# A change to a kernel

A Trainium2 kernel in raw Bass. Each change is traced through the code before it is run; then its result is given, and at the end why.

## The inputs

From the reference program:

~~~python
D_MODEL = 1024
BATCH = 1
SEQ = 512
DEPTH = 1
MEM_LEN = 256
H_MEM = 4
MEM_HD = 128
MEM_WIDTH = H_MEM * MEM_HD
Q_BLOCK = 128
H_MLA = 8
MLA_NOPE = 64
MLA_ROPE = 32
MLA_V = 64
Q_LORA = 384
KV_LORA = 256
ROPE_THETA = 10000.0
MLA_WIDTH = H_MLA * MLA_V
H_FOX = 8
FOX_HD = 64
FOX_WIDTH = H_FOX * FOX_HD
MIX_WIDTH = MLA_WIDTH + FOX_WIDTH
IN_SIZES = (Q_LORA, KV_LORA, MLA_ROPE, FOX_WIDTH, FOX_WIDTH, FOX_WIDTH, H_FOX)
IN_COLS = Q_LORA + KV_LORA + MLA_ROPE + 3 * FOX_WIDTH + H_FOX
D_FF = -(-(8 * D_MODEL) // (3 * 256)) * 256
EPS = 1e-6
kernel_name = "hymba_style_mla_fox_hybrid"
_drawn_inputs = setup_inputs
def setup_inputs(seed: int = 0) -> dict:
    key = jax.random.key(seed)
    ks = jax.random.split(key, 24)
    def dense(k, shape, fan_in):
        return jax.random.normal(k, shape, jnp.float32) * (fan_in ** -0.5)
    def gain(k, shape):
        return 1.0 + 0.02 * jax.random.normal(k, shape, jnp.float32)
    return {
        "x": jax.random.normal(ks[0], (BATCH, SEQ, D_MODEL), jnp.float32),
        "mem": jax.random.normal(ks[1], (BATCH, MEM_LEN, D_MODEL), jnp.float32),
        "mix_norm_g": gain(ks[2], (DEPTH, D_MODEL)),
        "w_in": dense(ks[3], (DEPTH, D_MODEL, IN_COLS), D_MODEL),
        "cq_norm_g": gain(ks[4], (DEPTH, Q_LORA)),
        "ckv_norm_g": gain(ks[5], (DEPTH, KV_LORA)),
        "w_uq": dense(ks[6], (DEPTH, Q_LORA, H_MLA * (MLA_NOPE + MLA_ROPE)), Q_LORA),
        "w_ukv": dense(ks[7], (DEPTH, KV_LORA, H_MLA * (MLA_NOPE + MLA_V)), KV_LORA),
        "forget_bias": jax.random.uniform(ks[8], (DEPTH, H_FOX), jnp.float32, 2.0, 6.0),
        "mla_out_g": gain(ks[9], (DEPTH, MLA_WIDTH)),
        "fox_out_g": gain(ks[10], (DEPTH, FOX_WIDTH)),
        "w_out": dense(ks[11], (DEPTH, MIX_WIDTH, D_MODEL), MIX_WIDTH),
        "mem_q_norm_g": gain(ks[12], (DEPTH, D_MODEL)),
        "mem_kv_norm_g": gain(ks[13], (DEPTH, D_MODEL)),
        "w_mq": dense(ks[14], (DEPTH, D_MODEL, MEM_WIDTH), D_MODEL),
        "w_mkv": dense(ks[15], (DEPTH, D_MODEL, 2 * MEM_WIDTH), D_MODEL),
        "w_mo": dense(ks[16], (DEPTH, MEM_WIDTH, D_MODEL), MEM_WIDTH),
        "ffn_norm_g": gain(ks[17], (DEPTH, D_MODEL)),
        "w_gate": dense(ks[18], (DEPTH, D_MODEL, D_FF), D_MODEL),
        "w_up": dense(ks[19], (DEPTH, D_MODEL, D_FF), D_MODEL),
        "w_down": dense(ks[20], (DEPTH, D_FF, D_MODEL), D_FF),
        "final_norm_g": gain(ks[21], (D_MODEL,)),
    }
def setup_inputs(seed=0):
    import zlib
    import numpy as np
    out = dict(_drawn_inputs(seed))
    spreads = {}
    factors = {'cq_norm_g': 5.555,
     'ckv_norm_g': 3.524,
     'mla_out_g': 5.284,
     'fox_out_g': 5.096,
     'mem_q_norm_g': 8.0,
     'mem_kv_norm_g': 8.0,
     'ffn_norm_g': 5.162,
     'final_norm_g': 2.74}
    for name, (base, spread) in spreads.items():
        noise = np.random.default_rng([zlib.crc32(name.encode()), seed]).standard_normal(out[name].shape)
        drawn = base * np.exp(spread * noise) if base else spread * noise
        out[name] = __import__('jax').numpy.asarray(drawn.astype(out[name].dtype))
    for name, factor in factors.items():
        out[name] = (out[name] * factor).astype(out[name].dtype)
    return out
~~~

## The kernel

This version passes the check below. Parts that the changes do not touch are left out, as marked.

~~~python
from contextlib import ExitStack
import numpy as np
import concourse.bass as bass
from concourse import mybir
F32 = mybir.dt.float32
F32R = mybir.dt.float32r
BF16 = mybir.dt.bfloat16
ALU = mybir.AluOpType
ACT = mybir.ActivationFunctionType
AX = mybir.AxisListType
P = 128
D = 1024
SEQ = 512
MEM = 256
NT = SEQ // P
NM = MEM // P
KD = D // P
NH = 8
HD = 64
ROPE = 32
QK = HD + ROPE
Q_LORA = 384
KV_LORA = 256
CQ, CKV = Q_LORA // P, KV_LORA // P
H_MEM = 4
MEM_HD = 128
D_FF = 2816
NF = D_FF // P
# ... lines 29 to 34 stand in the diff
FOX_SCALE = float(HD) ** -0.5
MEM_SCALE = float(MEM_HD) ** -0.5
MASKED = 1e30
P_OFF = [0, 128, 384, 768]
# ... lines 39 to 55 stand in the diff
        self.hi_turns = [0] * 8
        self.use = {}
    def add(self, key, bank, split=False):
        self.turns[bank] += 1
        if split:
            self.hi_turns[bank] += 1
        self.use[key] = (bank, self.turns[bank], self.hi_turns[bank])
def plan_banks():
    bk = Banks()
    for t in range(NT):
        for half in range(2):
# ... lines 67 to 77 left out
    def attention(heads):
        first, last = heads[0], heads[-1]
# ... lines 80 to 85 stand in the diff
            pt_turn[0] += 1
        def qkt(g):
            bk.add(("QT", g), 4, True)
# ... lines 89 to 95 stand in the diff
            scores(g, 3)
            scores(g, 2)
# ... lines 98 to 116 stand in the diff
    attention(list(range(NH)))
    bk.add(("cssq",), 7)
    bk.add(("ssq", 0), 6)
# ... lines 120 to 137 stand in the diff
        for half in range(2):
            bk.add(("h1T", t, half), (2 * t + half + 2) % 8, True)
# ... lines 140 to 153 left out
        for half in range(2):
# ... lines 155 to 162 left out
def build(nc, a, out):
    use = plan_banks()
    with ExitStack() as ctx:
# ... lines 166 to 178 left out
        ident = sb("ident", [P, P])
        ident_bf = sb("ident_bf", [P, P], BF16)
        mask_bf = sb("mask_bf", [P, P], BF16)
# ... lines 182 to 202 left out
        neg_max = sb("neg_max", [P, 2 * NH, NT])
        row_sum = sb("row_sum", [P, 2 * NH, NT])
        row_inv = sb("row_inv", [P, 2 * NH, NT])
        resid_flat = resid[:, :, :].rearrange("p t n -> p (t n)")
# ... lines 207 to 213 left out
        mem_row = resid_flat[:, 2560:3584]
# ... lines 215 to 222 left out
        def region(start, *dims):
            n = int(np.prod(dims))
            ap = arena[:, start:start + n]
            if len(dims) == 2:
                ap = ap.rearrange("p (a b) -> p a b", a=dims[0])
            return ap
        qt_hi, qt_lo, kt_hi, kt_lo = (region(i * 1024, 2, HALF) for i in range(4))
# ... lines 230 to 232 left out
        vf_hi, vf_lo = region(14336, NT, HALF), region(16384, NT, HALF)
# ... lines 234 to 240 stand in the diff
        mp_hi, mp_lo = region(18432, 4, HALF), region(20480, 4, HALF)
        mo_hi, mo_lo = region(14336, H_MEM, HALF), region(16384, H_MEM, HALF)
        ht_hi, ht_lo = region(0, NF, HALF), region(NF * HALF, NF, HALF)
        bank = [ctx.enter_context(nc.psum_tensor(f"bank{i}", [P, HALF], F32)) for i in range(8)]
        bank_full = [sem(f"bank_full{i}") for i in range(8)]
        bank_hi = [sem(f"bank_hi{i}") for i in range(8)]
        bank_free = [sem(f"bank_free{i}") for i in range(8)]
# ... lines 248 to 251 left out
        mem_loaded = [sem(f"mem_loaded{m}") for m in range(NM)]
# ... lines 253 to 261 left out
        xn_ready = sem("xn_ready")
# ... lines 263 to 266 left out
        max_ready = sem("max_ready")
        exp_done = sem("exp_done")
        inv_ready = sem("inv_ready")
# ... lines 270 to 276 left out
        silu_done = sem("silu_done")
        h_done = sem("h_done")
        h_hi_done = sem("h_hi_done")
        h_lo_done = sem("h_lo_done")
# ... lines 281 to 307 left out
        for stage in range(4):
# ... lines 309 to 336 left out
        for stage in range(4):
# ... lines 338 to 361 left out
        N_X, N_CQ, N_CKV, N_OUT, N_MEM, N_H1, N_H2, N_H3 = 0, 4, 8, 12, 20, 22, 26, 30
        def ssq_step(col):
            return col + 1 if col < N_CQ else col - 15
        def norm_step(col):
            if col < N_CQ:
                return col + 1
# ... lines 368 to 373 stand in the diff
        @block.sync
        def _(sp):
            def load_slab(n):
                key, pieces = slabs[n]
                slot = n % RAW
                if n >= RAW:
                    sp.wait_ge(w_lo_done, n - RAW + 1)
                for kk, width, c0, c1, src in pieces:
# ... lines 382 to 385 left out
                    sp.dma_start(dst, src).then_inc(w_loaded[slot], 16)
# ... lines 387 to 434 left out
        def _(pool):
# ... lines 436 to 453 left out
            def make_rstd(col, width, dim):
                if N_CQ <= col < N_MEM:
                    b, n, _ = use[("cssq",) if col < N_OUT else ("ssq", (col - N_OUT) // 4)]
                    pool.wait_ge(bank_free[b], n)
                else:
                    pool.wait_ge(ssq_ready, ssq_step(col))
                c = slice(col, col + width)
                link(pool.tensor_scalar(msq[:, c], ssq[:, c], 1.0 / dim, EPS, ALU.mult, ALU.add))
                pool.tensor_tensor(rstd[:, c], msq[:, c], neg_half[:, 0:width], ALU.pow).then_inc(rstd_ready, 1)
            for t in range(NT):
                make_rstd(N_X + t, 1, D)
            pool.wait_ge(xn_ready, XN_X + NT)
            for t in range(2, NT):
                b, turn, _ = use[("xT", t, 1)]
                pool.wait_ge(bank_full[b], turn)
            link(pool.memset(nat[:, :], 0.0))
# ... lines 470 to 477 stand in the diff
            def add_squares(g):
# ... lines 479 to 486 left out
            def add_latent_squares(c):
                if c in (0, CQ):
                    return
                pool.wait_ge(lat_sq_ready, c + 1)
                if c > 1:
                    pool.wait_ge(lat_sq_added, 1)
                if c > CQ:
                    pool.wait_ge(lat_sq_added, 2)
                acc = lat_acc[:, 0 if c < CQ else 1, :]
                pool.tensor_tensor(acc, acc, lat_tmp, ALU.add).then_inc(lat_sq_added, 1)
# ... lines 497 to 506 stand in the diff
                            add_latent_squares(name[1])
# ... lines 508 to 521 stand in the diff
        @block.scalar
        def _(act):
            chain = [0]
            def full(key):
                b, n, _ = use[key]
                act.wait_ge(bank_full[b], n)
                return b
            def take_hi(key, dst, rows_=slice(0, P), cols=slice(0, HALF), scale=1.0, view=None):
                b = full(key)
                src = bank[b][rows_, cols]
                if view:
                    src = view(src)
                act.activation(dst, src, ACT.Copy, scale=scale).then_inc(bank_hi[b], 1)
            def summed(key):
                b, n, _ = use[key]
                act.wait_ge(bank_free[b], n)
            def split_slab(n):
# ... lines 539 to 543 left out
                    act.wait_ge(*released[n - SPLIT])
# ... lines 545 to 554 stand in the diff
            for t in range(NT):
# ... lines 556 to 578 left out
            act.activation(fl[:, :, :], fe[:, :, :], ACT.Ln, bias=1.0).then_inc(forget_l, 1)
# ... lines 580 to 582 left out
            for t in range(NT):
                b = full(("qf", t))
                act.activation(nat_q[:, t, :, 0:HD], bank[b][:, :].rearrange("p (h c) -> p h c", h=NH), ACT.Copy,
                               scale=-FOX_SCALE).then_inc(bank_free[b], 1)
            for k in range(0, KD, 2):
                eat(("kf", k))
            for t in range(NT):
                b = full(("kf", t))
                act.activation(nat_k[:, t, :, 0:HD], bank[b][:, :].rearrange("p (h c) -> p h c", h=NH),
# ... lines 592 to 603 stand in the diff
            def attention(first, last, o_hi):
                def qk_hi(g):
                    take_hi(("QT", g), qt_hi[0:QK, g % 2, :], rows_=slice(0, QK))
                    take_hi(("KT", g), kt_hi[0:QK, g % 2, :], rows_=slice(0, QK))
                def head_out(g):
# ... lines 609 to 611 left out
                    act.wait_ge(bank_full[b], n)
# ... lines 613 to 618 left out
                    act.activation(o_hi[r, pair, :], bank[b][r, :], ACT.Copy,
# ... lines 620 to 629 stand in the diff
                            return
                        c = name[1]
                        fam = 0 if c < CQ else 1
                        if c in (2, CQ + 1):
                            act.wait_ge(lat_sq_added, 1 if c == 2 else 2)
                        act.activation(lat_acc[:, fam, :] if c in (0, CQ) else lat_tmp, bank[b][:, :],
                                       ACT.Square).then_inc(lat_sq_ready, 1)
# ... lines 637 to 660 stand in the diff
            def take_ssq(fam):
                b = full(("ssq", fam))
                act.activation(ssq[:, N_OUT + 4 * fam:N_OUT + 4 * fam + 4], bank[b][:, 0:4],
                               ACT.Copy).then_inc(bank_free[b], 1)
# ... lines 665 to 667 left out
            act.activation(ssq[:, N_CQ:N_CQ + 8], bank[b][:, 0:8], ACT.Copy).then_inc(bank_free[b], 1)
# ... lines 669 to 672 left out
            for t in range(NT):
                for n in range(2):
                    b = full(("uq", t, n))
                    act.activation(nat_q[:, t, 4 * n:4 * n + 4, 0:HD],
                                   bank[b][:, 0:384].rearrange("p (h c) -> p h c", h=4)[:, :, 0:HD], ACT.Copy,
# ... lines 678 to 687 stand in the diff
                    b = full(("ukv", t, n))
                    kv = bank[b][:, :].rearrange("p (h s c) -> p h s c", h=4, s=2)
                    kv_scale = rstd[:, N_CKV + t:N_CKV + t + 1]
                    act.activation(nat_k[:, t, 4 * n:4 * n + 4, 0:HD], kv[:, :, 0, :], ACT.Copy,
# ... lines 692 to 704 stand in the diff
                if t < NM:
                    eat(("mv", 2 * t))
# ... lines 707 to 764 left out
        def _(dve):
# ... lines 766 to 770 left out
            def take_lo(key, dst, hi, rows_=slice(0, P), cols=slice(0, HALF), scale=None, view=None):
                b, n, m = use[key]
                dve.wait_ge(bank_hi[b], m)
                src = bank[b][rows_, cols]
                if view:
                    src = view(src)
                if scale is None:
                    dve.tensor_tensor(dst, src, hi.bitcast(F32), ALU.subtract).then_inc(bank_free[b], 1)
                else:
                    dve.scalar_tensor_tensor(dst, src, scale, hi.bitcast(F32), ALU.mult,
                                             ALU.subtract).then_inc(bank_free[b], 1)
# ... lines 782 to 788 left out
            def eat(key):
                if number[key] >= 1:
                    split_slab(number[key] + 1)
# ... lines 792 to 801 stand in the diff
                if t == 1:
# ... lines 803 to 835 left out
            dve.wait_ge(bank_full[b], n)
# ... lines 837 to 839 left out
            dve.tensor_copy(nat_k[:, :, :, HD + 1], cum).then_inc(bank_free[b], 1)
            for k in range(0, KD, 2):
                eat(("kf", k))
# ... lines 843 to 854 stand in the diff
            def attention(first, last, o_hi, o_lo):
                def qk_lo(g):
                    r = slice(0, QK)
                    take_lo(("QT", g), qt_lo[r, g % 2, :], qt_hi[r, g % 2, :], rows_=r)
                    take_lo(("KT", g), kt_lo[r, g % 2, :], kt_hi[r, g % 2, :], rows_=r)
                def head_out(g):
                    r = slice(HD * (g % 2), HD * (g % 2) + HD)
                    c = (g % NH) // 2
# ... lines 863 to 872 stand in the diff
                        else:
                            take_lo(name, ct_lo[:, c, :], ct_hi[:, c, :], scale=g_lat[:, c:c + 1])
                qk_lo(first)
# ... lines 876 to 901 stand in the diff
            def norm_memory(m):
                for h in range(2):
                    s = slice(h * HALF, (h + 1) * HALF)
                    norm_rows(mem_row[:, s], mem_row[:, s], N_MEM + m, g_memkv[h]).then_inc(xn_ready, 1)
            attention(0, NH - 1, of_hi, of_lo)
            b, n, _ = use[("KT", NH - 1)]
            dve.wait_ge(bank_full[b], n)
# ... lines 909 to 913 left out
            for t in range(NT):
                for n in range(2):
                    b, _, _ = use[("uq", t, n)]
                    dve.wait_ge(nope_taken, 2 * t + n + 1)
                    if t or n:
                        before, turn, _ = use[("uq", t, 0) if n else ("uq", t - 1, 1)]
                        dve.wait_ge(bank_free[before], turn)
                    src = bank[b][:, 0:384].rearrange("p (h c) -> p h c", h=4)[:, :, HD:QK]
# ... lines 922 to 926 left out
                    dve.tensor_tensor(dst[:, :, 16:32], ra[:, :, 16:32], rb[:, :, 0:16],
# ... lines 928 to 936 stand in the diff
                    s = slice(256 * n, 256 * n + 256)
                    take_lo(("ukv", t, n), vm_lo[:, t, s].rearrange("p (h c) -> p h c", h=4),
# ... lines 939 to 952 stand in the diff
                    b, n, _ = use[("out", stage, t)]
                    if stage >= 2:
                        before, turn, _ = use[("out", stage - 2, t)]
                        dve.wait_ge(bank_free[before], turn)
                    dve.wait_ge(bank_full[b], n)
                    dve.scalar_tensor_tensor(resid[:, t, s], bank[b][:, :],
                                             rstd[:, N_OUT + 4 * fam + t:N_OUT + 4 * fam + t + 1], resid[:, t, s],
                                             ALU.mult, ALU.add).then_inc(bank_free[b], 1)
# ... lines 961 to 1046 left out
        def _(pe):
            def claim(key):
                b, n, _ = use[key]
                if n > 1:
                    pe.wait_ge(bank_free[b], n - 1)
                return b
            def ready(key):
                b, n, _ = use[key]
                pe.wait_ge(bank_free[b], n)
            def product(dst, a_hi, a_lo, b_hi, b_lo, first, last):
                pe.matmul(dst, a_hi, b_hi, start=first, stop=False, skip_group_check=True)
                pe.matmul(dst, a_hi, b_lo, start=False, stop=False, skip_group_check=True)
# ... lines 1059 to 1071 stand in the diff
                for s, key in enumerate(keys):
                    slab_ready(key)
                    for t in range(NT):
                        if s == 0 and tile_ready:
                            tile_ready(t)
                        for n in range(halves):
                            okey = out_key(t, n)
                            b = claim(okey) if s == 0 else use[okey][0]
                            for k in range(per):
                                c = chunks[s * per + k]
                                ts = slice(t * P, (t + 1) * P)
                                wh, wl = split_of(key, k, n * cols, (n + 1) * cols)
                                mm = product(bank[b][:, 0:cols], lhs_hi[:, c, ts], lhs_lo[:, c, ts], wh, wl,
                                             s == 0 and k == 0, s == len(keys) - 1 and k == per - 1)
                            last = t == NT - 1 and n == halves - 1
                            if s == len(keys) - 1:
                                mm.then_inc(bank_full[b], 1)
                            elif last:
                                mm.then_inc(w_used, 1)
                    if s == 0 and after_first:
                        after_first()
# ... lines 1093 to 1131 left out
            def attention(first, last, v_hi, v_lo):
                def qk_transposes(g):
                    h = g % NH
                    for name, src in (("QT", nat_q), ("KT", nat_k)):
                        b = claim((name, g))
# ... lines 1137 to 1153 stand in the diff
                    b = claim(("PT", g, part))
# ... lines 1155 to 1159 left out
                    mm.then_inc(bank_full[b], 1)
                def values(g):
# ... lines 1162 to 1170 left out
                    mm.then_inc(bank_full[b], 1)
                plan = fitted(first // NH)
                def fit(g, slot):
# ... lines 1174 to 1179 stand in the diff
                        if name == ("mk", 0):
# ... lines 1181 to 1186 left out
                    if quarter == 3:
                        mm.then_inc(bank_full[use[name][0]], 1)
# ... lines 1189 to 1214 stand in the diff
                                   start=True, stop=True)
                return mm
            def sum_squares(fam):
                b = claim(("ssq", fam))
                pe.wait_ge(sq_added, 3 * (fam + 1))
                sum_over_features(b, 0, sq_acc).then_inc(bank_full[b], 1)
# ... lines 1221 to 1228 left out
            pe.wait_ge(lat_sq_ready, NC_LAT)
            pe.wait_ge(lat_sq_added, NC_LAT - 2)
# ... lines 1231 to 1246 stand in the diff
                    ready(("ukv", t, n))
# ... lines 1248 to 1259 stand in the diff
                    b = claim(("mv", m)) if k == 0 else use[("mv", m)][0]
# ... lines 1261 to 1266 left out
                    if k == KD - 2:
                        mm.then_inc(bank_full[b], 1)
# ... lines 1269 to 1284 left out
            for step in MEM_STEPS:
# ... lines 1286 to 1290 left out
                elif kind == "MS":
                    ready(("mq", h))
                    ready(("mk", h))
                    for u in range(2):
                        b = claim(("MS", h, u))
                        for i in range(2):
                            q = slice((2 * u + i) * P, (2 * u + i + 1) * P)
                            mm = product(bank[b][:, i * MEM:(i + 1) * MEM], mq_hi[:, h, q], mq_lo[:, h, q],
# ... lines 1299 to 1305 stand in the diff
                            c0 = (h % 2) * D + t * MEM + j * P
                            mm = pe.transpose(bank[b][:, t * P:(t + 1) * P], work_flat[:, c0:c0 + P], ident[:, :])
                        mm.then_inc(bank_full[b], 1)
# ... lines 1309 to 1337 left out
            def claim_gate(f):
                if f >= 4:
                    pe.wait_ge(silu_done, f - 3)
                    pe.wait_ge(h_done, f - 3)
# ... lines 1342 to 1344 left out
            for half in range(2):
# ... lines 1346 to 1348 left out
                for name in ("gate", "up"):
                    mm = weights_times_tokens((name, 0), range(KD), s, xt_hi, xt_lo, where=s)
                    if half:
                        mm.then_inc(bank_full[use[(name, 0)][0]], 1)
            for f in range(1, NF):
                claim_gate(f)
                for name in ("gate", "up"):
                    slab_ready((name, f))
# ... lines 1357 to 1364 stand in the diff
                    b = use[("down", t, n)][0]
                    mm = product(bank[b][:, :], ht_hi[:, k, ts], ht_lo[:, k, ts],
# ... lines 1367 to 1375 stand in the diff
                    down(k, t)
            slab_ready(("down", NF - 2))
            pe.wait_ge(h_lo_done, NF)
# ... lines 1379 to 1392 left out
    both = [np.concatenate([m, m], axis=1) for m in (cos, sin)]
# ... lines 1394 to 1409 left out
~~~

## The check

Each version is built for the chip and then run in the instruction-level simulator with its race detector on. The run must end, and the outputs must be finite and agree with the reference within bounds. A version can fail by a data race, a semaphore race, a deadlock, NaN or inf, wrong values, a read of memory that it has not written, or a refusal by the build. The simulator fills memory that was never written with NaN and refuses most reads of bytes that still belong to an earlier tile.

## Change 1, to the kernel above

~~~diff
--- before.py
+++ after.py
@@ -29,6 +29,7 @@
 HALF = 512
 EPS = 1e-6
 SLOT = 1024
+TILE_ORDER = (3, 2, 0, 1)
 RAW = 3
 SPLIT = 2
 MLA_SCALE = float(QK) ** -0.5
@@ -39,17 +40,26 @@
 P_COLS = 1280
 NC_LAT = CQ + CKV
 RF = ROPE + NH
+MEMT_SLOT = (0, 5)
+MEM_SQUARE_SLOT = 3
 SLOTS = 3
 def fitted(fam):
-    names = [("cT", c) for c in range(NC_LAT)] if fam == 0 else [("mk", h) for h in range(H_MEM)]
-    first, room = (0, 8 * SLOTS) if fam == 0 else (SLOTS, 7 * SLOTS)
-    n = 4 * len(names)
-    return {first + q * room // n: (names[q // 4], q % 4) for q in range(n)}
+    plan = {}
+    names, first = [("cT", c) for c in range(NC_LAT - 1)], 0
+    if fam == 1:
+        names, first = [("mk", h) for h in range(H_MEM)], 8 * SLOTS - 4 * H_MEM
+        for m in range(NM):
+            for half in range(2):
+                plan[MEMT_SLOT[m] + half] = (("memT", m, half), 3)
+    room, n = 8 * SLOTS - first, 4 * len(names)
+    plan.update({first + q * room // n: (names[q // 4], q % 4) for q in range(n)})
+    return plan
 C_CQ, C_CKV, C_ROPE, C_QF, C_KF, C_VF, C_F = 0, 384, 640, 672, 1184, 1696, 2208
 MEM_STEPS = ([("mq", 0), ("mq", 1), ("MS", 0), ("mq", 2), ("MPT", 0), ("MS", 1), ("mq", 3), ("MPV", 0), ("MPT", 1),
               ("MS", 2), ("MPV", 1), ("mo", 0, 0, 0), ("mo", 0, 0, 1), ("MPT", 2), ("MS", 3), ("MPV", 2),
               ("mo", 0, 0, 2), ("mo", 0, 0, 3), ("MPT", 3), ("MPV", 3)]
              + [("mo", 0, 2, t) for t in range(NT)] + [("mo", 1, k, t) for t in range(NT) for k in (0, 2)])
+OUT_BANKS = [(4, 5, 7, 0), (1, 2, 3, 6)] * 2
 class Banks:
     def __init__(self):
         self.turns = [0] * 8
@@ -80,6 +90,8 @@
         plan = fitted(first // NH)
         def scores(g, i):
             bk.add(("S", g, i), s_turn[0] % 2)
+            if i == 2:
+                bk.use[("S", g, 0)] = bk.use[("S", g, 2)]
             s_turn[0] += 1
         def transposed(g, part):
             bk.add(("PT", g, part), 2 + pt_turn[0] % 2, True)
@@ -89,7 +101,7 @@
             bk.add(("KT", g), 5, True)
         def fit(g, slot):
             name, quarter = plan.get((g - first) * SLOTS + slot, (None, 0))
-            if name and quarter == 0:
+            if name and (quarter == 0 or name[0] == "memT"):
                 bk.add(name, 7, True)
         qkt(first)
         for g in heads:
@@ -98,19 +110,22 @@
             fit(g, 0)
             if g > first + 1:
                 bk.add(("PV", g - 2), 6, True)
+            if g < last:
+                qkt(g + 1)
             if g > first:
                 transposed(g - 1, 0)
             scores(g, 1)
-            if g < last:
-                qkt(g + 1)
             fit(g, 1)
             if g > first:
                 transposed(g - 1, 1)
-            scores(g, 0)
-            if g > first:
                 transposed(g - 1, 2)
             fit(g, 2)
         bk.add(("PV", last - 1), 6, True)
+        if first == 0:
+            bk.add(("cT", NC_LAT - 1), 7, True)
+        else:
+            for t in range(NT):
+                bk.add(("out", 0, t), OUT_BANKS[0][t])
         for part in range(3):
             transposed(last, part)
         bk.add(("PV", last), 6, True)
@@ -120,18 +135,14 @@
     for t in range(NT):
         for n in range(2):
             bk.add(("uq", t, n), 2 * t + n)
-    for half in range(2):
-        bk.add(("memT", 0, half), half, True)
     for t in range(NT):
         for n in range(2):
             bk.add(("ukv", t, n), 2 * t + n, True)
-    for half in range(2):
-        bk.add(("memT", 1, half), half, True)
     attention(list(range(NH, 2 * NH)))
     bk.add(("ssq", 1), 7)
-    for stage in range(4):
+    for stage in range(1, 4):
         for t in range(NT):
-            bk.add(("out", stage, t), 4 * (stage % 2) + t)
+            bk.add(("out", stage, t), OUT_BANKS[stage][t])
     for m in range(NM):
         bk.add(("mv", m), m, True)
     for t in range(NT):
@@ -234,7 +245,7 @@
         of_hi, of_lo = region(18432, NT, HALF), region(20480, NT, HALF)
         om_hi, om_lo = vf_hi, vf_lo
         mt_hi, mt_lo = (x[:, 4:8, :].rearrange("p a (b n) -> p (a b) n", b=2) for x in (xt_hi, xt_lo))
-        mem_junk = region(6656, 1, D)[:, 0, :]
+        mem_junk = [region(start, 1, D)[:, 0, :] for start in (6656, 12288)]
         mk_hi, mk_lo = region(9216, H_MEM, MEM), region(10240, H_MEM, MEM)
         mv_hi, mv_lo = region(11264, NM, HALF), region(12288, NM, HALF)
         mq_hi, mq_lo = region(0, H_MEM, HALF), region(2048, H_MEM, HALF)
@@ -368,6 +379,8 @@
             steps = {N_CQ: 5, N_CKV: 6, N_OUT: 7, N_MEM: 8, N_MEM + 1: 9, N_OUT + 4: 10}
             return steps[col] if col in steps else col - 11
         XN_X, XN_MEM, XN_H1, XN_H2, XN_H3 = 0, 4, 8, 12, 16
+        def score_col(i):
+            return 3 * P if i == 0 else 0
         def squares_added(g):
             return 3 * (g // NH) + (g % NH) // 2
         block = ctx.enter_context(nc.Block())
@@ -470,8 +483,7 @@
             pool.memset(nat_q[:, :, :, HD + 1:HD + 2], 1.0).then_inc(nat_cleared, 1)
             pool.memset(nat_k[:, :, :, HD:HD + 1], 1.0).then_inc(nat_cleared, 1)
             def normalise(g, i):
-                n = 4 * g + (3 - i)
-                pool.wait_ge(inv_ready, n + 1)
+                pool.wait_ge(inv_ready, 3 * g + {3: 1, 2: 2, 0: 2, 1: 3}[i])
                 s = (g % 2) * P_COLS + P_OFF[i]
                 p = resid_flat[:, s:s + P * (i + 1)]
                 pool.tensor_scalar(p, p, row_inv[:, g, i:i + 1], None, ALU.mult).then_inc(probs_ready, 1)
@@ -497,10 +509,12 @@
             for fam in range(2):
                 plan = fitted(fam)
                 for g in range(fam * NH, (fam + 1) * NH):
-                    for i in (3, 2, 1, 0):
+                    for i in TILE_ORDER:
                         normalise(g, i)
                     if g > fam * NH + 1:
                         add_squares(g - 2)
+                    if fam == 1 and g == NH + (MEM_SQUARE_SLOT - 1) // SLOTS:
+                        make_rstd(N_MEM + 1, 1, D)
                     for slot in range(SLOTS):
                         name, quarter = plan.get((g % NH) * SLOTS + slot, (None, 0))
                         if fam == 0 and name and quarter == 3:
@@ -508,14 +522,14 @@
                 add_squares((fam + 1) * NH - 2)
                 add_squares((fam + 1) * NH - 1)
                 if fam == 0:
+                    add_latent_squares(NC_LAT - 1)
                     make_rstd(N_CQ, 4, Q_LORA)
                     pool.wait_ge(rstd_ready, norm_step(N_CQ))
                     link(pool.tensor_scalar(q_scale[:, :], rstd[:, N_CQ:N_CQ + 4], -MLA_SCALE, None, ALU.mult))
                     make_rstd(N_CKV, 4, KV_LORA)
                 make_rstd(N_OUT + 4 * fam, 4, HALF)
                 if fam == 0:
-                    for m in range(NM):
-                        make_rstd(N_MEM + m, 1, D)
+                    make_rstd(N_MEM, 1, D)
             for base in (N_H1, N_H2, N_H3):
                 for t in range(NT):
                     make_rstd(base + t, 1, D)
@@ -545,10 +559,12 @@
                 act.activation(w_hi[:, n % SPLIT, 0:cols], w_raw[:, n % RAW, 0:cols], ACT.Copy).then_inc(w_hi_done, 1)
             def square_rows(src, junk, col):
                 act.activation(junk, src, ACT.Square, accum_out=ssq[:, col:col + 1]).then_inc(ssq_ready, 1)
+            def take_transposed_half(name, t, half, hi):
+                take_hi((name, t, half), hi[:, 4 * half:4 * half + 4, t * P:(t + 1) * P],
+                        view=lambda s: s.rearrange("p (c n) -> p c n", c=4))
             def take_transposed(name, t, hi):
                 for half in range(2):
-                    take_hi((name, t, half), hi[:, 4 * half:4 * half + 4, t * P:(t + 1) * P],
-                            view=lambda s: s.rearrange("p (c n) -> p c n", c=4))
+                    take_transposed_half(name, t, half, hi)
             def eat(key):
                 if number[key] >= 1:
                     split_slab(number[key] + 1)
@@ -592,12 +608,13 @@
                                ACT.Copy).then_inc(bank_free[b], 1)
             def exp_scores(g, i):
                 b, n, _ = use[("S", g, i)]
-                act.wait_ge(max_ready, 4 * g + (3 - i) + 1)
+                act.wait_ge(max_ready, 4 * g + {3: 1, 2: 3, 0: 3, 1: 4}[i])
                 s = (g % 2) * P_COLS + P_OFF[i]
-                w = P * (i + 1)
-                act.activation(resid_flat[:, s:s + w], bank[b][:, 0:w], ACT.Exp, scale=-1.0,
-                               bias=neg_max[:, g, i:i + 1],
-                               accum_out=row_sum[:, g, i:i + 1]).then_inc(bank_free[b], 1)
+                w, c = P * (i + 1), score_col(i)
+                ins = act.activation(resid_flat[:, s:s + w], bank[b][:, c:c + w], ACT.Exp, scale=-1.0,
+                                     bias=neg_max[:, g, i:i + 1], accum_out=row_sum[:, g, i:i + 1])
+                if i != 2:
+                    ins.then_inc(bank_free[b], 1)
             def pt_hi_half(g, part):
                 lo, hi = ((0, 512), (512, 1024), (1024, 1280))[part]
                 take_hi(("PT", g, part), pt_hi[:, g % 2, lo:hi], cols=slice(0, hi - lo))
@@ -620,10 +637,19 @@
                                    scale=g_out[r, g // 2:g // 2 + 1]).then_inc(bank_hi[b], 1)
                 plan = fitted(first // NH)
                 def fit(g, slot):
-                    name, quarter = plan.get((g - first) * SLOTS + slot, (None, 0))
-                    if name and quarter == 0:
+                    n = (g - first) * SLOTS + slot
+                    name, quarter = plan.get(n, (None, 0))
+                    if name and name[0] == "memT":
+                        take_transposed_half(*name, mt_hi)
+                    elif name:
+                        fit_product(name, quarter)
+                    if first and n == MEM_SQUARE_SLOT:
+                        act.wait_ge(mem_loaded[1], 16)
+                        square_rows(mem_row, mem_junk[1], N_MEM + 1)
+                def fit_product(name, quarter):
+                    if quarter == 0:
                         eat(name)
-                    if name and quarter == 3:
+                    if quarter == 3:
                         b = full(name)
                         if name[0] == "mk":
                             take_hi(name, mk_hi[:, name[1], :], cols=slice(0, MEM))
@@ -637,24 +663,28 @@
                         take_hi(name, ct_hi[:, c, :], scale=g_lat[:, c:c + 1])
                 qk_hi(first)
                 for g in range(first, last + 1):
-                    exp_scores(g, 3)
-                    exp_scores(g, 2)
+                    for i in (3, 2, 0):
+                        exp_scores(g, i)
                     fit(g, 0)
                     if g > first + 1:
                         head_out(g - 2)
+                    if g < last:
+                        qk_hi(g + 1)
                     if g > first:
                         pt_hi_half(g - 1, 0)
                     exp_scores(g, 1)
-                    if g < last:
-                        qk_hi(g + 1)
                     fit(g, 1)
                     if g > first:
                         pt_hi_half(g - 1, 1)
-                    exp_scores(g, 0)
-                    if g > first:
                         pt_hi_half(g - 1, 2)
                     fit(g, 2)
                 head_out(last - 1)
+                if first == 0:
+                    for quarter in (0, 3):
+                        fit_product(("cT", NC_LAT - 1), quarter)
+                else:
+                    for k in (4, 6):
+                        eat(("out", 0, k))
                 for part in range(3):
                     pt_hi_half(last, part)
                 head_out(last)
@@ -678,10 +708,8 @@
                                    scale=q_scale[:, t:t + 1]).then_inc(nope_taken, 1)
                     if t == 1 and n == 1:
                         act.wait_ge(mem_loaded[0], 48)
-                        square_rows(mem_row, mem_junk, N_MEM)
-            eat(("ukv", 0))
-            take_transposed("memT", 0, mt_hi)
-            for k in range(1, CKV):
+                        square_rows(mem_row, mem_junk[0], N_MEM)
+            for k in range(CKV):
                 eat(("ukv", k))
             for t in range(NT):
                 for n in range(2):
@@ -692,13 +720,9 @@
                                    scale=kv_scale).then_inc(act_chain, 1)
                     act.activation(vm_hi[:, t, 256 * n:256 * n + 256].rearrange("p (h c) -> p h c", h=4),
                                    kv[:, :, 1, :], ACT.Copy, scale=kv_scale).then_inc(bank_hi[b], 1)
-                    if t == 1 and n == 1:
-                        act.wait_ge(mem_loaded[1], 16)
-                        square_rows(mem_row, mem_junk, N_MEM + 1)
-            take_transposed("memT", 1, mt_hi)
             attention(NH, 2 * NH - 1, om_hi)
             take_ssq(1)
-            for stage in range(4):
+            for stage in range(1, 4):
                 for k in (4, 6) if stage < 2 else (0, 2):
                     eat(("out", stage, k))
             for t in range(NT):
@@ -792,10 +816,12 @@
             def norm_rows(dst, src, col, gain):
                 dve.wait_ge(rstd_ready, norm_step(col))
                 return dve.scalar_tensor_tensor(dst, src, rstd[:, col:col + 1], gain, ALU.mult, ALU.mult)
+            def take_transposed_half(name, t, half, hi, lo):
+                s = (slice(None), slice(4 * half, 4 * half + 4), slice(t * P, (t + 1) * P))
+                take_lo((name, t, half), lo[s], hi[s], view=lambda x: x.rearrange("p (c n) -> p c n", c=4))
             def take_transposed(name, t, hi, lo):
                 for half in range(2):
-                    s = (slice(None), slice(4 * half, 4 * half + 4), slice(t * P, (t + 1) * P))
-                    take_lo((name, t, half), lo[s], hi[s], view=lambda x: x.rearrange("p (c n) -> p c n", c=4))
+                    take_transposed_half(name, t, half, hi, lo)
             dve.wait_ge(g_mix_loaded, 16)
             for t in range(NT):
                 norm_rows(x_rows[t], resid[:, t, :], N_X + t, g_mix).then_inc(xn_ready, 1)
@@ -843,12 +869,14 @@
             def negated_max(g, i):
                 b, n, _ = use[("S", g, i)]
                 dve.wait_ge(bank_full[b], n)
-                dve.tensor_reduce(neg_max[:, g, i:i + 1], bank[b][:, 0:P * (i + 1)], AX.X,
+                c = score_col(i)
+                dve.tensor_reduce(neg_max[:, g, i:i + 1], bank[b][:, c:c + P * (i + 1)], AX.X,
                                   ALU.min).then_inc(max_ready, 1)
             def invert(g, i):
                 b, n, _ = use[("S", g, i)]
                 dve.wait_ge(bank_free[b], n)
-                dve.reciprocal(row_inv[:, g, i:i + 1], row_sum[:, g, i:i + 1]).then_inc(inv_ready, 1)
+                c = slice(0, 3, 2) if i == 2 else slice(i, i + 1)
+                dve.reciprocal(row_inv[:, g, c], row_sum[:, g, c]).then_inc(inv_ready, 1)
             def pt_lo_half(g, part):
                 lo, hi = ((0, 512), (512, 1024), (1024, 1280))[part]
                 take_lo(("PT", g, part), pt_lo[:, g % 2, lo:hi], pt_hi[:, g % 2, lo:hi], cols=slice(0, hi - lo))
@@ -863,10 +891,18 @@
                     take_lo(("PV", g), o_lo[r, c, :], o_hi[r, c, :], rows_=r, scale=g_out[r, g // 2:g // 2 + 1])
                 plan = fitted(first // NH)
                 def fit(g, slot):
-                    name, quarter = plan.get((g - first) * SLOTS + slot, (None, 0))
-                    if name and quarter == 0:
+                    n = (g - first) * SLOTS + slot
+                    name, quarter = plan.get(n, (None, 0))
+                    if name and name[0] == "memT":
+                        take_transposed_half(*name, mt_hi, mt_lo)
+                    elif name:
+                        fit_product(name, quarter)
+                    if first and n == MEM_SQUARE_SLOT + 1:
+                        norm_memory(1)
+                def fit_product(name, quarter):
+                    if quarter == 0:
                         eat(name)
-                    if name and quarter == 3:
+                    if quarter == 3:
                         c = name[1]
                         if name[0] == "mk":
                             take_lo(name, mk_lo[:, c, :], mk_hi[:, c, :], cols=slice(0, MEM))
@@ -876,26 +912,30 @@
                 for g in range(first, last + 1):
                     negated_max(g, 3)
                     negated_max(g, 2)
+                    negated_max(g, 0)
                     invert(g, 3)
+                    invert(g, 2)
                     fit(g, 0)
                     if g > first + 1:
                         head_out(g - 2)
-                    invert(g, 2)
+                    if g < last:
+                        qk_lo(g + 1)
+                    negated_max(g, 1)
                     if g > first:
                         pt_lo_half(g - 1, 0)
-                    negated_max(g, 1)
-                    if g < last:
-                        qk_lo(g + 1)
                     invert(g, 1)
                     fit(g, 1)
                     if g > first:
                         pt_lo_half(g - 1, 1)
-                    negated_max(g, 0)
-                    if g > first:
                         pt_lo_half(g - 1, 2)
-                    invert(g, 0)
                     fit(g, 2)
                 head_out(last - 1)
+                if first == 0:
+                    for quarter in (0, 3):
+                        fit_product(("cT", NC_LAT - 1), quarter)
+                else:
+                    for k in (4, 6):
+                        eat(("out", 0, k))
                 for part in range(3):
                     pt_lo_half(last, part)
                 head_out(last)
@@ -928,9 +968,7 @@
                                       ALU.add).then_inc(bank_free[b], 1)
                     if t == 1 and n == 1:
                         norm_memory(0)
-            eat(("ukv", 0))
-            take_transposed("memT", 0, mt_hi, mt_lo)
-            for k in range(1, CKV):
+            for k in range(CKV):
                 eat(("ukv", k))
             for t in range(NT):
                 for n in range(2):
@@ -939,14 +977,12 @@
                             vm_hi[:, t, s].rearrange("p (h c) -> p h c", h=4),
                             scale=rstd[:, N_CKV + t:N_CKV + t + 1],
                             view=lambda x: x.rearrange("p (h s c) -> p h s c", h=4, s=2)[:, :, 1, :])
-                    if t == 1 and n == 1:
-                        norm_memory(1)
-            take_transposed("memT", 1, mt_hi, mt_lo)
             attention(NH, 2 * NH - 1, om_hi, om_lo)
             dve.wait_ge(x_again, 16)
             for stage in range(4):
-                for k in (4, 6) if stage < 2 else (0, 2):
-                    eat(("out", stage, k))
+                if stage:
+                    for k in (4, 6) if stage < 2 else (0, 2):
+                        eat(("out", stage, k))
                 fam, s = stage // 2, slice(HALF * (stage % 2), HALF * (stage % 2) + HALF)
                 dve.wait_ge(rstd_ready, norm_step(N_OUT + 4 * fam))
                 for t in range(NT):
@@ -1059,13 +1095,15 @@
                 return pe.matmul(dst, a_lo, b_hi, start=False, stop=last, skip_group_check=True)
             def slab_ready(key):
                 pe.wait_ge(w_lo_done, number[key] + 1)
+            def transpose_half(name, t, half, src):
+                b = claim((name, t, half))
+                for c in range(4):
+                    mm = pe.transpose(bank[b][:, c * P:(c + 1) * P],
+                                      src[:, (4 * half + c) * P:(4 * half + c + 1) * P], ident[:, :])
+                mm.then_inc(bank_full[b], 1)
             def transpose_rows(name, t, src):
                 for half in range(2):
-                    b = claim((name, t, half))
-                    for c in range(4):
-                        mm = pe.transpose(bank[b][:, c * P:(c + 1) * P],
-                                          src[:, (4 * half + c) * P:(4 * half + c + 1) * P], ident[:, :])
-                    mm.then_inc(bank_full[b], 1)
+                    transpose_half(name, t, half, src)
             def tokens_times_weights(keys, out_key, lhs_hi, lhs_lo, cols, chunks, halves=1, tile_ready=None,
                                      after_first=None):
                 per = slabs[number[keys[0]]][1][0][0]
@@ -1137,17 +1175,20 @@
                         for t in range(NT):
                             mm = pe.transpose(bank[b][0:QK, t * P:(t + 1) * P], src[:, t, h, :], ident[:, :])
                         mm.then_inc(bank_full[b], 1)
-                def scores(g, i):
-                    b = claim(("S", g, i))
-                    if i == 3:
+                def scores(g, *tiles):
+                    b = claim(("S", g, tiles[0]))
+                    if tiles[0] == 3:
                         ready(("QT", g))
                         ready(("KT", g))
-                    w = P * (i + 1)
-                    q, k = slice(i * P, w), slice(0, w)
-                    product(bank[b][:, 0:w], qt_hi[0:QK, g % 2, q], qt_lo[0:QK, g % 2, q], kt_hi[0:QK, g % 2, k],
-                            kt_lo[0:QK, g % 2, k], True, False)
-                    pe.matmul(bank[b][:, i * P:w], ident_bf[:, :], mask_bf[:, :], start=False, stop=True,
-                              skip_group_check=True).then_inc(bank_full[b], 1)
+                    for i in tiles:
+                        w = P * (i + 1)
+                        q, k = slice(i * P, w), slice(0, w)
+                        c = score_col(i)
+                        product(bank[b][:, c:c + w], qt_hi[0:QK, g % 2, q], qt_lo[0:QK, g % 2, q],
+                                kt_hi[0:QK, g % 2, k], kt_lo[0:QK, g % 2, k], True, False)
+                        mm = pe.matmul(bank[b][:, c + i * P:c + w], ident_bf[:, :], mask_bf[:, :], start=False,
+                                       stop=True, skip_group_check=True)
+                    mm.then_inc(bank_full[b], 1)
                 def probs_transposes(g, part):
                     if part == 0:
                         pe.wait_ge(probs_ready, 4 * (g + 1))
@@ -1174,6 +1215,13 @@
                     name, quarter = plan.get((g - first) * SLOTS + slot, (None, 0))
                     if not name:
                         return
+                    if name[0] == "memT":
+                        if name[2] == 0:
+                            pe.wait_ge(xn_ready, XN_MEM + 2 * (name[1] + 1))
+                        transpose_half(*name, mem_row)
+                        return
+                    fit_product(name, quarter)
+                def fit_product(name, quarter):
                     if quarter == 0:
                         slab_ready(name)
                         claim(name)
@@ -1189,26 +1237,34 @@
                 qk_transposes(first)
                 for g in range(first, last + 1):
                     scores(g, 3)
-                    scores(g, 2)
+                    scores(g, 2, 0)
                     fit(g, 0)
                     if g > first + 1:
                         values(g - 2)
+                    if g < last:
+                        qk_transposes(g + 1)
                     if g > first:
                         probs_transposes(g - 1, 0)
                     scores(g, 1)
-                    if g < last:
-                        qk_transposes(g + 1)
                     fit(g, 1)
                     if g > first:
                         probs_transposes(g - 1, 1)
-                    scores(g, 0)
-                    if g > first:
                         probs_transposes(g - 1, 2)
                     fit(g, 2)
                 values(last - 1)
+                if first == 0:
+                    for quarter in range(4):
+                        fit_product(("cT", NC_LAT - 1), quarter)
+                else:
+                    out_projection(0)
                 for part in range(3):
                     probs_transposes(last, part)
                 values(last)
+            def out_projection(stage):
+                fam = stage // 2
+                tokens_times_weights([("out", stage, k) for k in ((4, 6) if stage < 2 else (0, 2))],
+                                     lambda t, n: ("out", stage, t), *((of_hi, of_lo), (om_hi, om_lo))[fam],
+                                     HALF, [0, 1, 2, 3])
             def sum_over_features(b, col, squares):
                 for t in range(NT):
                     mm = pe.matmul(bank[b][:, col + t:col + t + 1], squares[:, t * P:(t + 1) * P], ones[:, 0:1],
@@ -1231,16 +1287,13 @@
             sum_over_features(b, 0, lat_acc[:, 0, :])
             sum_over_features(b, 4, lat_acc[:, 1, :]).then_inc(bank_full[b], 1)
             sum_squares(0)
+            ready(("PV", NH - 1))
             for c in range(NC_LAT):
                 ready(("cT", c))
             tokens_times_weights([("uq", k) for k in range(CQ)], lambda t, n: ("uq", t, n), ct_hi, ct_lo, 384,
                                  [0, 1, 2], 2)
-            pe.wait_ge(xn_ready, XN_MEM + 2)
-            transpose_rows("memT", 0, mem_row)
             tokens_times_weights([("ukv", k) for k in range(CKV)], lambda t, n: ("ukv", t, n), ct_hi, ct_lo, 512,
                                  [3, 4], 2)
-            pe.wait_ge(xn_ready, XN_MEM + 4)
-            transpose_rows("memT", 1, mem_row)
             for t in range(NT):
                 for n in range(2):
                     ready(("uq", t, n))
@@ -1248,12 +1301,10 @@
             pe.wait_ge(krope_nat, 2)
             attention(NH, 2 * NH - 1, vm_hi, vm_lo)
             sum_squares(1)
-            for stage in range(4):
-                fam = stage // 2
-                oh, ol = ((of_hi, of_lo), (om_hi, om_lo))[fam]
-                ready(("PV", NH * (fam + 1) - 1))
-                tokens_times_weights([("out", stage, k) for k in ((4, 6) if stage < 2 else (0, 2))],
-                                     lambda t, n: ("out", stage, t), oh, ol, HALF, [0, 1, 2, 3])
+            for stage in range(1, 4):
+                if stage == 2:
+                    ready(("PV", 2 * NH - 1))
+                out_projection(stage)
             for k in range(0, KD, 2):
                 slab_ready(("mv", k))
                 for m in range(NM):
@@ -1299,7 +1350,7 @@
                                          mk_hi[:, h, :], mk_lo[:, h, :], True, True)
                         mm.then_inc(bank_full[b], 1)
                 elif kind == "MPT":
-                    pe.wait_ge(inv_ready, 64 + 4 * (h + 1))
+                    pe.wait_ge(inv_ready, 3 * 2 * NH + 4 * (h + 1))
                     for j in range(NM):
                         b = claim(("MPT", h, j))
                         for t in range(NT):
@@ -1357,8 +1408,6 @@
                     if f < 4:
                         claim((name, f))
                     with_all_tokens((name, f))
-            pe.wait_ge(silu_done, NF)
-            pe.wait_ge(h_done, NF)
             def down(k, t):
                 ts = slice(t * P, (t + 1) * P)
                 for n in range(2):
@@ -1367,9 +1416,14 @@
                                  *split_of(("down", k), 0, n * HALF, (n + 1) * HALF), k == 0, k == NF - 1)
                     if k == NF - 1:
                         mm.then_inc(bank_full[b], 1)
-                    elif t == NT - 1 and n == 1:
+                    elif t == (1 if k == 0 else NT - 1) and n == 1:
                         mm.then_inc(w_used, 1)
-            for k in range(NF - 2):
+            slab_ready(("down", 0))
+            pe.wait_ge(h_lo_done, 1)
+            for t in (2, 3, 0, 1):
+                claim_gate({2: NF, 3: NF + 1, 0: NF + 2, 1: NF + 3}[t])
+                down(0, t)
+            for k in range(1, NF - 2):
                 slab_ready(("down", k))
                 pe.wait_ge(h_lo_done, k + 1)
                 for t in range(NT):
~~~

### Trace

1. Hunks in order.
 - `TILE_ORDER`, `MEMT_SLOT`, `MEM_SQUARE_SLOT`, `fitted`: cT4 leaves the fitted slots; memT enters family 1.
 - `OUT_BANKS` and `plan_banks`: S tiles 2 and 0 share one bank turn, memT goes to bank 7, `qkt` moves, out stage 0 is planned before the last PT.
 - `mem_junk` gains a second area at 12288.
 - Pool: new `inv_ready` counts, and N_MEM+1 rstd moves into family 1.
 - ACT, DVE: joint exp/invert, memT halves, cT4 or stage-0 eats after `head_out(last - 1)`.
 - PE: joint `scores`, `out_projection`, `ready(("PV", NH - 1))` moved, MPT count, down-0 waits.

2. `fitted`. Family 0: n=16, room 24, so slots 0,1,3,4,6,...,22 are distinct. Family 1: first = 24-16 = 8, so mk takes 8..23; memT takes 0,1 and 5,6. No key collides. cT4 is handled explicitly on PE, ACT, DVE and Pool.

3. Does the joint S bank hold its sums? Tile 2 uses columns 0:384 and tile 0 uses 384:512. Tile 0's `start` clears written-bits over the whole bank. The Trainium skill's PSUM page says such a start clears bits and not data. Tile 2's mask matmul has already been issued, and PE matmuls complete in order, so no later add touches tile 2. Tile 0's mask lands on `c + 0 : c + 128` = 384:512. The sums hold.

4. Semaphores of the joint bank. PE increments `bank_full` once. ACT increments `bank_free` for i=3, 0 and 1, so there are three turns per head, matching three `bk.add` calls. DVE maxima run 3,2,0,1, raising `max_ready` to 4g+1,+2,+3,+4. exp of 2 waits for 4g+3, so DVE has finished both reads before ACT reads the bank; no collision there. The next claim waits for exp of 0, behind exp of 2 on ACT's strict FIFO. `invert(g, 2)` waits on the same increment; the row sums of both tiles come from ACT in that order, exp of 2 without its own increment. Is that sum complete? The row sum of 2 precedes a full second ACTIVATE whose completion signals, and the ACT queue is FIFO, so the increment follows it.

5. Reciprocal `slice(0, 3, 2)` takes columns 0 and 2 of four: an element step of two on the free dimension, [P,2] on both sides. Column 1 waits for its own exp. `inv_ready` gains 3 per head: Pool's 1,2,2,3 match order 3,2,1. At the end it is 48, and MPT waits for 48+4(h+1). `probs_ready` still gains 4.

6. Attention order, first trip g=0: PE runs scores 3, scores (2,0), fit, QT/KT of 1, scores 1. ACT runs exp 3,2,0, `qk_hi(1)`, exp 1. DVE runs maxima 3,2,0, inverts 3,2, `qk_lo(1)`, max 1, invert 1. Each wait has its producer ahead.
 Middle g=5: PE runs values(3), QT(6), PT(4,0), S(5,1), PT(4,1), PT(4,2). PT(4,0) wants `probs_ready` 20; the last Pool product of head 4 needs invert(4,1), done in trip 4. PT(4,2) claims the bank of PT(4,0), freed by `pt_lo_half(4,0)` before `invert(5,1)`. DVE's max of S(5,1) needs only PE's S(5,1), which precedes PT(4,2). No cycle.
 `qt_hi` slot (g+1)%2 was last read by scores(g-1,1), earlier on PE. Probability slot g%2 was last read by PT(g-2), issued in trip g-1, before S(g,3), which the exps wait on. Both reuses are ordered.

7. cT4 after `values(last - 1)`. The eat convention splits one slab ahead, so cT4's slab was split at the eat of cT3. Bank 7 is claimed after cT3 is freed. ACT waits for `lat_sq_added` 2 (from c=1 and c=2), and Pool later raises it to 3 after `lat_sq_ready` 5. PE waits for NC_LAT-2 = 3. Pool's wait for head 7's output cannot block ACT, which squares c=4 before `head_out(last)`. Family 0 closes.

8. Memory rows in family 1. `mem_row` is 2560:3584, and the two probability slots end at 2560. memT0 is transposed in slots 0 and 1 after `xn_ready` 6, given by `norm_memory(0)` in the uq phase. Slot 3 is g=9 slot 0: ACT squares row tile 1, `ssq_ready` reaching 6 = 21-15. Pool waits for it after the products of g=8 and before those of 9; ACT needs no product of 9 to get there. `rstd_ready` becomes 9, as `norm_step` expects, and DVE normalises in slot 4. DVE's earlier max of S(9,1) needs PT(8,0), which needs only Pool's products of head 8. PE's slot 5 waits for `xn_ready` 8. No cycle in these lines.

9. Who issues the second memory load, and when? Its lines are left out. A load placed ahead of slab mk0 in the sync stream would matter, because `eat(("ukv", 1))` now precedes memT0 and wants the slab after it. The printed lines neither show nor exclude that; it remains an unseen risk.

10. `mem_junk[1]`, columns 12288..13311, coincides with `mv_lo`, written much later by DVE after ACT's mv split. The other tenants of that area, apart from the later `ht_lo`, are left out. ACT's write follows its waits on every ukv bank, hence the ct reads of those products. mt lies over `xt[:, 4:8, :]`, last read by cT4 and written after it. No printed overlap is open.

11. Out stage 0. Banks 4,5,7,0 follow the last QT, KT, mk3 and S tiles, all freed before the eats. `eat(("out", 0, 6))` splits the slab after it, needing the first out slab's release; PE gives that after its four tiles without waiting for the last PT. `of` is complete through the earlier `ready(("PV", NH - 1))`. `ssq 1` claims bank 7 after out(0,2), which DVE frees once `x_again` and rstd step 7 arrive; neither needs `ssq 1` in the printed lines. The x reload's place in the sync stream is left out too. Stage 2 reuses the banks of stage 0, and its explicit `before` wait still names the previous resid update. Stage 1 takes bank 6 after PV(15), and stage 2 waits for `PV(15)`'s `om` results.

12. Down. Removed: full waits for silu and h. Added: `claim_gate` 22,23,24,25, demanding counts 19,20,21,22, with t = 2,3,0,1. Gate f=18 is residue 2, f=19 is 3, f=20 is 0, f=21 is 1, which matches t if gate/up and down share pair 2t, 2t+1; the plan lines are left out. `h_lo_done` 1 covers k=0. `w_used` increments once, at t=1, the last in that order.

13. Names: `out_projection` is defined before the family-1 call runs, and `take_transposed_half(*name, mt_hi)` drops the literal "memT" into `name`, followed by m and half, as the signature wants. `bank_hi` turns exist, since memT and cT4 are added with split.

14. No printed line breaks an order or count. The riskiest new access is ACT's exp of tile 2 beside DVE's read of tile 0 in the same bank; `max_ready` 4g+3 closes it. The residual risk is an unseen load position, a possible deadlock, and the unseen down bank map. The forecast is a pass.

Verdict before the run: it passes the check (chance of passing: 77 in 100).

### Result

The version passed the check.

## Why change 1 passed

A near version failed with a data race:

~~~text
PsumBankConflict: PSUM bank conflict (core 0): Activation READ(bank1) and the earlier DVE READ(bank1) both use PSUM bank 1, partitions 0-31, and nothing orders them: the earlier instruction is DVE instruction #46 and engine Activation is only synchronized with DVE instructions through #45.
Prior Instruction I-1730 : DVE TensorReduce wait:S[bank_full1]>=4 out=[dt.float32@neg_max_set:[[64, 128], [1, 1]]] in=[dt.float32@bank1_set+384:[[512, 128], [1, 128]]] op=AluOpType.min axis=AxisListType.X  update:S[max_ready]++1
[cut]
~~~

From that version to this one:

~~~diff
--- before.py
+++ after.py
@@ -609,5 +609,5 @@
             def exp_scores(g, i):
                 b, n, _ = use[("S", g, i)]
-                act.wait_ge(max_ready, 4 * g + TILE_ORDER.index(i) + 1)
+                act.wait_ge(max_ready, 4 * g + {3: 1, 2: 3, 0: 3, 1: 4}[i])
                 s = (g % 2) * P_COLS + P_OFF[i]
                 w, c = P * (i + 1), score_col(i)
~~~

The easiest place to break is the bank that score tiles 2 and 0 now share. PE fills columns 0:384 and 384:512 and raises `bank_full` once, so DVE can still be reducing tile 0 when ACT is ready for tile 2.

The PSUM page of the Trainium skill supplies the rule: ScalarE and VectorE may not use one bank and quadrant at the same time. That holds for two reads and for disjoint columns.

DVE raises `max_ready` in the order 3, 2, 0, 1. The map `{3: 1, 2: 3, 0: 3, 1: 4}` therefore holds exp of tile 2 until both maxima of the bank are done.

The near version used `TILE_ORDER.index(i) + 1`, which gives 2 for tile 2 and the same values for the other tiles. Its message names the DVE reduction at `bank1_set+384` with 128 columns. This is tile 0 of head 0, since the `neg_max_set` output has no offset. Activation was synchronized only through #45, likely the maximum of tile 2, while #46 was still unordered. The message does not print the Activation instruction; it is likely exp of tile 2.

At the other end, only exp of tile 0 raises `bank_free`, after exp of tile 2 on the same in-order queue. The simulator's pass settles nothing about the chip; not run there.

The trace in hindsight. The forecast was right. Step 4 decided it: `max_ready` reaches 4g+3 only after both DVE reads of the shared bank, and step 14 names that as the riskiest access. The near run confirms that one count fewer for tile 2 is a conflict.

Steps 9, 10, 11 and 12 rested partly on left-out lines: the memory load's place, other tenants of the scratch area, the x reload, and the bank map of the down products. Step 7 also took the slab order from the `eat` convention. The pass settles these doubts for the simulator: no deadlock, race or wrong value came of them.

To carry over. When two tiles are packed into one PSUM bank and quadrant, check that each engine's access is ordered against the other engine's accesses to any column of that bank and quadrant, not just to its own tile.
